# A change to a kernel

A Trainium2 kernel in Tile. Each change is traced through the code before it is run; then its result is given, and at the end why.

## The inputs

From the reference program:

~~~python
D_MODEL = 1024
BATCH = 1
SEQ = 1024
DEPTH = 2
N_MIXERS = 2
N_ATTN_LAYERS = (DEPTH + 1) // 2
N_SGU_LAYERS = DEPTH // 2
N_HEADS = 16
N_KV_HEADS = 4
HEAD_DIM = 64
Q_PER_KV = N_HEADS // N_KV_HEADS
WINDOW = 128
BLOCK = 128
Q_DIM = N_HEADS * HEAD_DIM
KV_DIM = N_KV_HEADS * HEAD_DIM
QKV_DIM = Q_DIM + 2 * KV_DIM
ALIBI_MAX_BIAS = 8.0
CHUNK = 128
SGU_HALF = 3 * D_MODEL
N_SGU_GROUPS = 8
SGU_GROUP_DIM = SGU_HALF // N_SGU_GROUPS
D_FF = 2816
CONV_WIDTH = 3
EPS = 1e-6
kernel_name = "hybrid_swa_sgu_convffn_trunk"
_drawn_inputs = setup_inputs
def setup_inputs(seed: int = 0) -> dict:
    key = jax.random.key(seed)
    ks = jax.random.split(key, 24)
    f32 = jnp.float32
    def nrm(k, shape, scale):
        return jax.random.normal(k, shape, f32) * scale
    nA, nB = N_ATTN_LAYERS, N_SGU_LAYERS
    return {
        "x": nrm(ks[0], (BATCH, SEQ, D_MODEL), 1.0),
        "attn_w_qkv": nrm(ks[1], (nA, D_MODEL, QKV_DIM), D_MODEL ** -0.5),
        "attn_b_qkv": nrm(ks[2], (nA, QKV_DIM), 0.02),
        "attn_sinks": nrm(ks[3], (nA, N_HEADS), 1.0),
        "attn_w_o": nrm(ks[4], (nA, Q_DIM, D_MODEL), Q_DIM ** -0.5),
        "attn_b_o": nrm(ks[5], (nA, D_MODEL), 0.02),
        "sgu_w_in": nrm(ks[6], (nB, D_MODEL, 2 * SGU_HALF), D_MODEL ** -0.5),
        "sgu_ln_g": 1.0 + nrm(ks[7], (nB, SGU_HALF), 0.05),
        "sgu_ln_b": nrm(ks[8], (nB, SGU_HALF), 0.02),
        "sgu_w_s": nrm(ks[9], (nB, N_SGU_GROUPS, CHUNK, CHUNK), CHUNK ** -0.5),
        "sgu_b_s": 1.0 + nrm(ks[10], (nB, N_SGU_GROUPS, CHUNK), 0.05),
        "sgu_w_out": nrm(ks[11], (nB, SGU_HALF, D_MODEL), SGU_HALF ** -0.5),
        "ffn_w_in": nrm(ks[12], (DEPTH, D_MODEL, 2 * D_FF), D_MODEL ** -0.5),
        "ffn_conv_w": nrm(ks[13], (DEPTH, CONV_WIDTH, D_FF), CONV_WIDTH ** -0.5),
        "ffn_conv_b": nrm(ks[14], (DEPTH, D_FF), 0.02),
        "ffn_w_out": nrm(ks[15], (DEPTH, D_FF, D_MODEL), D_FF ** -0.5),
        "norm_mix_pre": 1.0 + nrm(ks[16], (DEPTH, D_MODEL), 0.05),
        "norm_mix_post": 1.0 + nrm(ks[17], (DEPTH, D_MODEL), 0.05),
        "norm_ffn_pre": 1.0 + nrm(ks[18], (DEPTH, D_MODEL), 0.05),
        "norm_ffn_post": 1.0 + nrm(ks[19], (DEPTH, D_MODEL), 0.05),
    }
def setup_inputs(seed=0):
    import zlib
    import numpy as np
    out = dict(_drawn_inputs(seed))
    spreads = {}
    factors = {'sgu_ln_g': 3.713, 'sgu_ln_b': 21.816, 'ffn_conv_b': 3.548, 'sgu_b_s': 4.823}
    for name, (base, spread) in spreads.items():
        noise = np.random.default_rng([zlib.crc32(name.encode()), seed]).standard_normal(out[name].shape)
        drawn = base * np.exp(spread * noise) if base else spread * noise
        out[name] = __import__('jax').numpy.asarray(drawn.astype(out[name].dtype))
    for name, factor in factors.items():
        out[name] = (out[name] * factor).astype(out[name].dtype)
    return out
~~~

## The kernel

This version passes the check below. Parts that the changes do not touch are left out, as marked.

~~~python
from collections import deque
from contextlib import ExitStack
import concourse.bass as bass
import concourse.tile as tile
from concourse import mybir
from concourse.masks import make_identity
from concourse._compat import with_exitstack
F32 = mybir.dt.float32
F32R = mybir.dt.float32r
AF = mybir.ActivationFunctionType
ALU = mybir.AluOpType
P = 128
D = 1024
S = 1024
KC = D // P
NT = S // P
HALF = 512
NHEAD = 16
QD = 1024
KVD = 256
HD = 64
SGH = 3072
NG = 8
DFF = 2816
EPS = 1e-6
NEG = -1.0e30
PLAIN_FFN = 1
PLAIN_V = 1
@with_exitstack
def trunk_kernel(
    ctx: ExitStack,
    tc: tile.TileContext,
    x, w_qkv, b_qkv, sinks, w_o, b_o,
    sw_in, ln_g, ln_b, w_s, b_s, sw_out,
    fw_in, conv_w, conv_b, fw_out,
    n_mix_pre, n_mix_post, n_ffn_pre, n_ffn_post,
    out,
):
    nc = tc.nc
    x = x[0]
    out = out[0]
    const = ctx.enter_context(tc.tile_pool(name="const", bufs=1))
    hp = ctx.enter_context(tc.tile_pool(name="hp", bufs=1))
    accp = ctx.enter_context(tc.tile_pool(name="accp", bufs=NT))
    rawp = ctx.enter_context(tc.tile_pool(name="rawp", bufs=2))
    wp = ctx.enter_context(tc.tile_pool(name="wp", bufs=8))
    tap = ctx.enter_context(tc.tile_pool(name="tap", bufs=8))
    work = ctx.enter_context(tc.tile_pool(name="work", bufs=3))
    xnp = ctx.enter_context(tc.tile_pool(name="xnp", bufs=4))
    gainp = ctx.enter_context(tc.tile_pool(name="gainp", bufs=1))
    tiny = ctx.enter_context(tc.tile_pool(name="tiny", bufs=4))
    dram = ctx.enter_context(tc.tile_pool(name="dram", bufs=1, space=bass.MemoryType.DRAM))
    psum = ctx.enter_context(tc.tile_pool(name="psum", bufs=4, space=bass.MemoryType.PSUM))
    pso = ctx.enter_context(tc.tile_pool(name="pso", bufs=2, space=bass.MemoryType.PSUM))
    pst = ctx.enter_context(tc.tile_pool(name="pst", bufs=2, space=bass.MemoryType.PSUM))
    def mm_bank():
        return psum.tile([P, HALF], F32, name="mm", tag="mm")
    def out_bank():
        return pso.tile([P, HALF], F32, name="ob", tag="ob")
    def tr_bank():
        return pst.tile([P, HALF], F32, name="tb", tag="tb")
    ident = const.tile([P, P], F32, name="ident")
    make_identity(nc, ident)
    mhalf = const.tile([P, NT], F32, name="mhalf")
    nc.gpsimd.memset(mhalf, -0.5)
    def columns(name, rows):
        stage = work.tile([P, D], F32, name="stage", tag="work")
        n = 0
        for r in rows:
            dst = stage[n:n + r.shape[0], :P]
            if len(r.shape) == 3:
                dst = dst.rearrange("r (i d) -> r i d", i=r.shape[1])
            nc.sync.dma_start(out=dst, in_=r)
            n += r.shape[0]
        t = mm_bank()
        nc.tensor.transpose(out=t[:, :n], in_=stage[:n, :P], identity=ident[:n, :n])
        sb = const.tile([P, n], F32, name=name)
        nc.scalar.copy(out=sb, in_=t[:, :n])
        return sb
    cws, lncols = [], []
    def bcast(name, row, n, pool):
        t = pool.tile([P, n], F32, name=name, tag=name)
        nc.sync.dma_start(out=t, in_=row.partition_broadcast(P))
        return t
    def unit(src_aps, shape):
        raw = rawp.tile(shape, F32, name="raw", tag="raw")
        for sl, src in src_aps:
            nc.sync.dma_start(out=raw[sl], in_=src)
        hi = wp.tile(shape, F32R, name="whi", tag="w")
        lo = wp.tile(shape, F32R, name="wlo", tag="w")
        nc.scalar.copy(out=hi, in_=raw)
        nc.vector.tensor_tensor(out=lo, in0=raw, in1=hi.bitcast(F32), op=ALU.subtract)
        return hi, lo
    ALLS = (slice(None),)
    def in_unit(w, col):
        return unit([(ALLS, w[:, col:col + P].rearrange("(c p) n -> p c n", p=P))], [P, KC, P])
    def out_unit(src_aps):
        return unit(src_aps, [P, D])
    def passes(hi, lo, mhi, mlo):
        return ((hi, mhi), (hi, mlo), (lo, mhi))
    def in_proj(wu, h, half, parts=1):
        ps = mm_bank()
        m = HALF // parts
        for i in range(parts):
            cs = slice(i * m, (i + 1) * m)
            n = 0
            for k in range(KC):
                for a, b in passes(*wu, *h[half]):
                    nc.tensor.matmul(ps[:, cs], a[:, k, :], b[:, k, cs], start=n == 0, stop=n == 3 * KC - 1)
                    n += 1
        return ps
    def half_of(i):
        return slice(i * HALF, (i + 1) * HALF)
    def tok(t):
        return slice(t * P, (t + 1) * P)
    def rstd_of(ss, scale, n=1):
        r = tiny.tile([P, n], F32, name="rstd", tag="rstd")
        nc.gpsimd.tensor_scalar(out=r, in0=ss, scalar1=scale, scalar2=EPS, op0=ALU.mult, op1=ALU.add)
        nc.gpsimd.tensor_tensor(out=r, in0=r, in1=mhalf[:, :n], op=ALU.pow)
        return r
    def rms(src, junk):
        ss = tiny.tile([P, 1], F32, name="ss", tag="ss")
        if len(junk.shape) == 3:
            src = src.rearrange("p (k q) -> p k q", q=P)
        nc.scalar.activation(junk, src, AF.Square, accum_out=ss)
        return rstd_of(ss, 1.0 / D)
    def new_half(i):
        return (hp.tile([P, KC, HALF], F32R, name=f"hhi{i}", tag=f"hhi{i}"),
                hp.tile([P, KC, HALF], F32R, name=f"hlo{i}", tag=f"hlo{i}"))
    deferred = deque()
    def poke(keep=0):
        if len(deferred) > keep:
            deferred.popleft()()
    def flush(keep=0):
        while len(deferred) > keep:
            poke(keep)
    def new_xn():
        flush(3)
        return xnp.tile([P, D], F32, name="xn", tag="xn")
    def h_slots(h, t):
        if len(h) == t // 4:
            h.append(new_half(t // 4))
        return [a[:, :, tok(t % 4)] for a in h[t // 4]]
    def pre_norm(xt, xn, g, h, t):
        hhi, hlo = h_slots(h, t)
        r = rms(xt, hlo)
        nc.vector.scalar_tensor_tensor(out=xn, in0=xt, scalar=r, in1=g, op0=ALU.mult, op1=ALU.mult)
        def transposes():
            for q in range(2):
                tp = tr_bank().rearrange("p (k q) -> p k q", q=P)
                ks = slice(4 * q, 4 * q + 4)
                for k in range(4):
                    nc.tensor.transpose(out=tp[:, k, :], in_=xn[:, tok(4 * q + k)], identity=ident)
                nc.scalar.copy(out=hhi[:, ks], in_=tp)
                nc.vector.tensor_tensor(out=hlo[:, ks], in0=tp, in1=hhi.bitcast(F32)[:, ks], op=ALU.subtract)
        deferred.append(transposes)
    class Sub:
        def __init__(self, x_src, x_dst, g_post, g_pre, bias=None):
            self.x_src, self.x_dst = x_src, x_dst
            self.acc = [None] * NT
            self.bias = bias
            self.gpost = bcast("gpost", g_post, D, gainp)
            self.gpre = None if g_pre is None else bcast("gpre", g_pre, D, gainp)
            self.h = []
            self.ss = {}
        def xtile(self, t):
            if self.gpre is not None:
                xt = work.tile([P, D], F32, name="xt", tag="work")
            else:
                if t % 4 == 0:
                    self.xh = [hp.tile([P, 2, D], F32, name="xh", tag=tag) for tag in
                               (("hhi0", "hlo0") if t == 0 else ("hhi1", "hlo1"))]
                xt = self.xh[t // 2 % 2][:, t % 2, :]
            nc.sync.dma_start(out=xt, in_=self.x_src[tok(t), :])
            return xt
        def part(self, chunks, t, nh, ps, begun=False, last=True, y=None, junk=None):
            acc = self.acc[t][:, half_of(nh)]
            n, end = 0, 3 * len(chunks) - 1
            for ahi, alo, whi, wlo in chunks:
                for a, b in passes(ahi, alo, whi, wlo):
                    nc.tensor.matmul(ps, a, b[:, half_of(nh)], start=n == 0 and not begun, stop=n == end,
                                     skip_group_check=begun)
                    n += 1
            nc.vector.tensor_tensor(out=acc, in0=ps, in1=acc, op=ALU.add)
            if last:
                if t not in self.ss:
                    self.ss[t] = tiny.tile([P, 2], F32, name="ss2", tag="ss2")
                src = acc
                if len(junk.shape) == 3:
                    src = acc.rearrange("p (k q) -> p k q", q=P)
                nc.scalar.activation(junk, src, AF.Square, accum_out=self.ss[t][:, nh:nh + 1])
                nc.vector.tensor_tensor(out=y[:, half_of(nh)], in0=acc, in1=self.gpost[:, half_of(nh)], op=ALU.mult)
        def finish(self, t, y, xn=None):
            ss, xt = self.ss[t], self.xtile(t)
            ms = tiny.tile([P, 2], F32, name="ms", tag="ms")
            nc.vector.tensor_scalar(out=ms[:, 0:1], in0=ss[:, 0:1], scalar1=1.0 / D, scalar2=EPS,
                                    op0=ALU.mult, op1=ALU.add)
            nc.vector.scalar_tensor_tensor(out=ms[:, 1:2], in0=ss[:, 1:2], scalar=1.0 / D, in1=ms[:, 0:1],
                                           op0=ALU.mult, op1=ALU.add)
            r = tiny.tile([P, 1], F32, name="rstd", tag="rstd")
            nc.gpsimd.tensor_tensor(out=r, in0=ms[:, 1:2], in1=mhalf[:, :1], op=ALU.pow)
            final = self.gpre is None
            for cs in ([half_of(0), half_of(1)] if final else [slice(0, D)]):
                nc.vector.scalar_tensor_tensor(out=xt[:, cs], in0=y[:, cs], scalar=r, in1=xt[:, cs],
                                               op0=ALU.mult, op1=ALU.add)
                nc.sync.dma_start(out=self.x_dst[tok(t), cs], in_=xt[:, cs])
            if not final:
                pre_norm(xt, xn or new_xn(), self.gpre, self.h, t)
        def add(self, chunks, t, last):
            if self.acc[t] is None:
                self.acc[t] = accp.tile([P, D], F32, name="acc", tag="acc")
                nc.sync.dma_start(out=self.acc[t], in_=self.bias.partition_broadcast(P))
            y = new_xn() if last else None
            for nh in range(2):
                junk = h_slots(self.h, t)[0][:, 4 * nh:4 * nh + 4] if last else None
                self.part(chunks, t, nh, out_bank(), False, last, y, junk)
            if last:
                self.finish(t, y, y)
    def attention(x_src, x_dst, g_in, g_post, g_pre):
        with tc.tile_pool(name="attn", bufs=1) as ap, tc.tile_pool(name="attn2", bufs=2) as ap2, \
                tc.tile_pool(name="aact", bufs=4) as aact:
            h = []
            xts = []
            def load_x(t):
                xt = accp.tile([P, D], F32, name="x0", tag="acc")
                nc.sync.dma_start(out=xt, in_=x_src[tok(t), :])
                xts.append(xt)
            def v_weights(kk):
                return unit([(ALLS, w_qkv[0, half_of(kk), QD + KVD:].rearrange("(c p) n -> p c n", p=P))],
                            [P, 4, KVD])
            load_x(0)
            wv = [v_weights(0)]
            gin = bcast("gpre", g_in, D, gainp)
            pre_norm(xts[0], new_xn(), gin, h, 0)
            wv.append(v_weights(1))
            load_x(1)
            pre_norm(xts[1], new_xn(), gin, h, 1)
            vb = ap.tile([P, KVD], F32, name="vb")
            nc.sync.dma_start(out=vb, in_=b_qkv[0, QD + KVD:].partition_broadcast(P))
            qrow = b_qkv[0, 0:QD].rearrange("(p i r d) -> p r i d", p=2, i=2, r=4)
            cols = columns("att_cols", [b_qkv[0, QD:QD + KVD].rearrange("(c d) -> c d", d=P)] +
                           [qrow[p] for p in range(2)])
            kb = ap.tile([P, 2], F32, name="kb")
            nc.vector.tensor_scalar(out=kb, in0=cols[:, 0:2], scalar1=HD ** -0.5, scalar2=None, op0=ALU.mult)
            sk = bcast("sk", sinks[0], NHEAD, ap)
            dist = ap.tile([P, 2 * P], F32, name="dist")
            nc.gpsimd.iota(dist, pattern=[[-1, 2 * P]], base=P, channel_multiplier=1,
                           allow_small_or_imprecise_dtypes=True)
            nc.gpsimd.affine_select(out=dist, in_=dist, compare_op=ALU.is_ge, fill=-NEG, base=P,
                                    pattern=[[-1, 2 * P]], channel_multiplier=1)
            nc.gpsimd.affine_select(out=dist, in_=dist, compare_op=ALU.is_ge, fill=-NEG, base=-1,
                                    pattern=[[1, 2 * P]], channel_multiplier=-1)
            vt2 = [tap.tile([P, 4, KVD], F32, name="vt", tag="ta") for _ in range(2)]
            vt = [vt2[t // 4][:, t % 4, :] for t in range(NT)]
            def v_proj(t):
                ps = mm_bank()
                hhi, hlo = h[t // 4]
                sl = tok(t % 4)
                n = 0
                for k in range(KC):
                    for a, b in passes(hhi, hlo, *wv[k // 4]):
                        nc.tensor.matmul(ps[:, :KVD], a[:, k, sl], b[:, k % 4, :], start=n == 0, stop=n == 23)
                        n += 1
                nc.vector.tensor_tensor(out=vt[t], in0=ps[:, :KVD], in1=vb, op=ALU.add)
            keys = [[tap.tile([P, S], F32R, name="keys", tag="ta") for _ in range(2)] for _ in range(2)]
            ku, qu = {}, {}
            qs = [tap.tile([P, 2, HALF], F32R, name="qt", tag="ta") for _ in range(2)]
            def side(i):
                return slice(i * HD, (i + 1) * HD)
            def heads(c):
                return 8 * (c // 4) + c % 4, 8 * (c // 4) + 4 + c % 4
            def k_proj(p, half):
                if half == 0:
                    ku[p] = in_unit(w_qkv[0], QD + p * P)
                ps = in_proj(ku[p], h, half)
                kt = ap.tile([P, HALF], F32, name="kt")
                nc.scalar.activation(kt, ps, AF.Identity, bias=kb[:, p:p + 1], scale=HD ** -0.5)
                cs = half_of(half)
                for i in range(2):
                    own, other = side(i), side(1 - i)
                    khi, klo = keys[i]
                    nc.scalar.copy(out=khi[own, cs], in_=kt[own])
                    nc.vector.tensor_tensor(out=klo[own, cs], in0=kt[own], in1=khi.bitcast(F32)[own, cs],
                                            op=ALU.subtract)
                    for z in keys[i]:
                        z = z.bitcast(F32)
                        nc.sync.dma_start(out=z[other, cs], in_=z[own, cs])
            def q_proj(c, half):
                if half == 0:
                    qu[c] = unit([((slice(None), slice(None), slice(i * HD, (i + 1) * HD)),
                                   w_qkv[0, :, hd * HD:(hd + 1) * HD].rearrange("(c p) n -> p c n", p=P))
                                  for i, hd in enumerate(heads(c))], [P, KC, P])
                ps = in_proj(qu[c], h, half)
                lo = ap2.tile([P, HALF], F32R, name="qlo")
                for i in range(2):
                    own, other = side(i), side(1 - i)
                    q = qs[half][:, i, :]
                    nc.scalar.activation(q[own], ps[own], AF.Identity, bias=cols[own, 2 + c:3 + c])
                    nc.vector.scalar_tensor_tensor(out=lo[own], in0=ps[own], scalar=cols[own, 2 + c:3 + c],
                                                   in1=q.bitcast(F32)[own], op0=ALU.add, op1=ALU.subtract)
                    nc.sync.dma_start(out=q.bitcast(F32)[other], in_=lo.bitcast(F32)[own])
            def keys0(b, n):
                return P if 2 * b + n == 0 else 0
            bias, kept = {}, {}
            def scores(c, b):
                p, r = c // 4, c % 4
                if b == 0:
                    bias[c] = ap2.tile([P, 2, 2 * P], F32, name="bias")
                    for i in range(2):
                        nc.vector.tensor_scalar(out=bias[c][:, i, :], in0=dist,
                                                scalar1=-(2.0 ** (-8.0 * (heads(c)[i] + 1) / NHEAD)),
                                                scalar2=None, op0=ALU.mult)
                sp = [tr_bank().rearrange("p (i k) -> p i k", i=2) for _ in range(2)]
                for n in range(2):
                    t = 2 * b + n
                    seen = slice(max(t - 1, 0) * P, (max(t - 1, 0) + 2) * P)
                    for i in range(2):
                        for m, k in enumerate(keys[i]):
                            nc.tensor.matmul(sp[n][:, i, :], qs[b // 2][:, i, tok(t % 4)], k[:, seen],
                                             start=m == 0, stop=m == 1)
                pr = xnp.tile([P, D], F32, name="pr", tag="xn").rearrange("p (i n k) -> p i n k", i=2, n=2)
                mx = tiny.tile([P, 2, 2], F32, name="mx", tag="mx")
                for i in range(2):
                    for n in range(2):
                        k0 = keys0(b, n)
                        nc.vector.tensor_tensor_reduce(
                            out=pr[:, i, n, k0:], in0=sp[n][:, i, :2 * P - k0], in1=bias[c][:, i, k0:],
                            op0=ALU.add, op1=ALU.max, scale=1.0, scalar=NEG, accum_out=mx[:, i, n:n + 1])
                skb = sk[:, 8 * p + r:8 * p + r + 5:4].unsqueeze(2).broadcast_to([P, 2, 2])
                nm = tiny.tile([P, 2, 2], F32, name="nm", tag="nm")
                nc.vector.tensor_tensor(out=mx, in0=mx, in1=skb, op=ALU.max)
                nc.vector.tensor_scalar(out=nm, in0=mx, scalar1=-1.0, scalar2=None, op0=ALU.mult)
                es = tiny.tile([P, 2, 2], F32, name="es", tag="es")
                nc.vector.tensor_tensor(out=es, in0=skb, in1=mx, op=ALU.subtract)
                den = tiny.tile([P, 2, 2], F32, name="den", tag="den")
                nc.scalar.activation(es, es, AF.Exp)
                for i in range(2):
                    for n in range(2):
                        k0 = keys0(b, n)
                        nc.scalar.activation(pr[:, i, n, k0:], pr[:, i, n, k0:], AF.Exp,
                                             bias=nm[:, i, n:n + 1], accum_out=den[:, i, n:n + 1])
                nc.vector.tensor_tensor(out=den, in0=den, in1=es, op=ALU.add)
                nc.vector.reciprocal(out=den, in_=den)
                for i in range(2):
                    for n in range(2):
                        k0 = keys0(b, n)
                        nc.vector.tensor_scalar(out=pr[:, i, n, k0:], in0=pr[:, i, n, k0:],
                                                scalar1=den[:, i, n:n + 1], scalar2=None, op0=ALU.mult)
                return pr
            def values(c, b, pr):
                p = c // 4
                pt = work.tile([P, D], F32, name="pt", tag="work").rearrange("p (n k i q) -> p n k i q", n=2, k=2, i=2)
                for n in range(2):
                    k0 = keys0(b, n) // P
                    tp = mm_bank().rearrange("p (k i q) -> p k i q", k=2, i=2)
                    for kb in range(k0, 2):
                        for i in range(2):
                            nc.tensor.transpose(out=tp[:, kb, i, :], in_=pr[:, i, n, tok(kb)], identity=ident)
                    nc.scalar.copy(out=pt[:, n, k0:], in_=tp[:, k0:])
                po = mm_bank()[:, :2 * P].rearrange("p (n q) -> p n q", n=2)
                steps = [(kb, n, m) for kb, n, m in ((0, 0, 1), (1, 0, 2), (2, 1, 1)) if 2 * b - 1 + kb >= 0]
                for m, (kb, n, w) in enumerate(steps):
                    for i in range(2):
                        own = side(i)
                        probs = pt.rearrange("p n k i q -> p (n k) i q")[:, n + kb:n + kb + w, i, :]
                        vals = vt[2 * b - 1 + kb][:, p * P + i * HD:p * P + (i + 1) * HD]
                        nc.tensor.matmul(po[own, n:n + w], vals, probs, start=m == 0, stop=m == len(steps) - 1,
                                         skip_group_check=True)
                if c % 2 == 0:
                    if b == 0:
                        kept[c] = [wp.tile([P, NT, P], F32R, name="akept", tag="w") for _ in range(2)]
                    ahi, alo = (a[:, 2 * b:2 * b + 2, :] for a in kept[c])
                else:
                    ahi = aact.tile([P, 2, P], F32R, name="ahi", tag="act")
                    alo = aact.tile([P, 2, P], F32R, name="alo", tag="act")
                nc.scalar.copy(out=ahi, in_=po)
                nc.vector.tensor_tensor(out=alo, in0=po, in1=ahi.bitcast(F32), op=ALU.subtract)
                return ahi, alo
            for t in range(2, NT):
                load_x(t)
            def token_tile(t):
                if t + 2 < NT:
                    pre_norm(xts[t + 2], new_xn(), gin, h, t + 2)
                poke()
                v_proj(t)
                if t % 4 == 3:
                    k_proj(0, t // 4)
                    q_proj(0, t // 4)
            first_tiles = (range(NT - 1), (NT - 1,))
            for t in first_tiles[0]:
                token_tile(t)
            cws.extend(columns(f"cw{i}", [conv_w[i].rearrange("k (c d) -> (k c) d", d=P),
                                          conv_b[i].rearrange("(c d) -> c d", d=P)]) for i in range(2))
            lncols.append(columns("lncol", [v[0].rearrange("(c d) -> c d", d=P) for v in (ln_g, ln_b)]))
            sub = Sub(x_src, x_dst, g_post, g_pre, bias=b_o[0])
            items = [(c, b) for c in range(8) for b in range(NT // 2)]
            probs, acts, wo = {}, {}, {}
            LAG = 1
            for i in range(len(items) + LAG + 1):
                if i < len(items):
                    c, b = items[i]
                    if 0 < i < len(first_tiles):
                        for t in first_tiles[i]:
                            token_tile(t)
                    probs[i] = scores(c, b)
                    if c == 3 and b >= 2:
                        k_proj(1, b - 2)
                    if c < 7 and b % 2 == 1:
                        q_proj(c + 1, b // 2)
                j = i - LAG
                if 0 <= j < len(items):
                    acts[j] = values(*items[j], probs.pop(j))
                j -= 1
                if 0 <= j < len(items):
                    c, b = items[j]
                    if b == 0:
                        wo[c] = out_unit([((slice(n * HD, (n + 1) * HD),), w_o[0, hd * HD:(hd + 1) * HD, :])
                                          for n, hd in enumerate(heads(c))])
                    ahi, alo = acts.pop(j)
                    if c % 2 == 0:
                        continue
                    for n in range(2):
                        t = 2 * b + n
                        parts = [(ahi[:, n, :], alo[:, n, :], *wo[c])]
                        if c - 1 in kept:
                            parts.insert(0, tuple(a[:, t, :] for a in kept[c - 1]) + wo[c - 1])
                        sub.add(parts, t, c == 7)
            return sub.h
    H4 = KC // 2
    def sub_(out, a, b, eng=None):
        (eng or nc.vector).tensor_tensor(out=out, in0=a, in1=b, op=ALU.subtract)
    def add_(out, a, b, eng=None):
        (eng or nc.vector).tensor_tensor(out=out, in0=a, in1=b, op=ALU.add)
    class Blocks:
        def __init__(self, h):
            self.h = h
            self.t = {}
        def steps(self):
            (h0, l0), (h1, l1) = self.h
            def f(t):
                return t.bitcast(F32)
            for name, pool, tag in (("T2", tap, "ta"), ("T1", tap, "ta"), ("T3", accp, "acc"), ("T4", accp, "acc")):
                self.t[name] = [[pool.tile([P, 2, HALF], F32R, name=name, tag=tag) for _ in range(2)]
                                for _ in range(2)]
            def split(name, q, t):
                hi, lo = (x[q] for x in self.t[name])
                nc.scalar.copy(out=hi, in_=t)
                sub_(lo, t, f(hi))
            def temp():
                return work.tile([P, 2, HALF], F32, name="tsum", tag="work")
# ... lines 451 to 479 left out
        def __getitem__(self, name):
            if name in self.t:
                hi, lo = self.t[name]
                return lambda k: (hi[k // 2][:, k % 2, :], lo[k // 2][:, k % 2, :])
            half, k0 = {"B11": (0, 0), "B21": (0, H4), "B12": (1, 0), "B22": (1, H4)}[name]
            hi, lo = self.h[half]
            return lambda k: (hi[:, k0 + k, :], lo[:, k0 + k, :])
    TERMS = (("A11", "B11"), ("S2", "T2"), ("A12", "B21"), ("S1", "T1"), ("S3", "T3"), ("S4", "B22"), ("A22", "T4"))
# ... lines 488 to 508 left out
    def pair_unit(w, c0, c1, first=False):
        raws = []
        for col in (c0, c1):
            raw = rawp.tile([P, KC, P], F32, name="raw", tag="raw")
            nc.sync.dma_start(out=raw, in_=w[:, col:col + P].rearrange("(c p) n -> p c n", p=P))
            raws.append(raw)
        sa = xnp.tile([P, 2, H4, P], F32, name="sums", tag="xn")
        sb = xnp.tile([P, 2, H4, P], F32, name="sums", tag="xn")
        def split(src):
            t = wp.tile([P, 2, H4, P], F32R, name="wsum", tag="w")
            nc.scalar.copy(out=t[:, 0], in_=src)
            sub_(t[:, 1], src, t.bitcast(F32)[:, 0])
            return t
# ... lines 522 to 546 left out
    def pair_product(wsum, name, blocks):
        def go(bank, first):
            n = 0
            for k in range(H4):
                for x, y in passes(wsum[:, 0, k, :], wsum[:, 1, k, :], *blocks[name](k)):
                    nc.tensor.matmul(bank, x, y, start=first and n == 0, stop=n == 3 * H4 - 1,
                                     skip_group_check=True)
                    n += 1
        return go
    def pair_chain(ws, blocks, out):
        pu = gainp.tile([P, 2, HALF], F32, name="pu", tag="gpost")
        u2 = gainp.tile([P, 2, HALF], F32, name="u2", tag="gpre")[:, 0]
        a, b, c = out_bank(), mm_bank(), mm_bank()
        yield from chain([pair_product(w, t[1], blocks) for w, t in zip(ws, TERMS)], pu[:, 0], u2, pu[:, 1], a, b, c,
                         out)
    def first_chain(ws, blocks, out, p1):
# ... lines 563 to 570 left out
        u4 = gainp.tile([P, 2, HALF], F32, name="pu", tag="gpost")[:, 0]
        u2 = gainp.tile([P, 2, HALF], F32, name="u2", tag="gpre")[:, 0]
# ... lines 573 to 585 left out
    NPAIR = 6
    AHEAD = 2, 3
    class Group:
        def __init__(self, n, temps, src):
            self.n = n
            self.src = src
            self.A, self.B = [{} for _ in range(n)], [{} for _ in range(n)]
            self.temps = [pool.tile([P, 2, HALF], F32, name="sums", tag=tag) for pool, tag in temps]
        def split(self, src):
            t = wp.tile([P, 2, HALF], F32R, name="osum", tag="w")
            nc.scalar.copy(out=t[:, 0], in_=src)
            sub_(t[:, 1], src, t.bitcast(F32)[:, 0])
            return t
        def operands(self, name, g):
            s1, t2 = (self.temps[g][:, i] for i in range(2))
            x, y = {"P1": ((0, 0), (0, 0)), "P2": ((0, 1), (1, 0)), "P6": ((0, 0), t2), "P5": (s1, (0, 0)),
                    "P7": ((1, 0), (0, 1)), "P3": ((0, 1), (1, 1)), "P4": ((1, 1), (1, 0))}[name]
            return self.A[g][x] if type(x) is tuple else x, self.B[g][y] if type(y) is tuple else y
        def plus(self, dst, src):
            nc.gpsimd.dma_start(out=dst, in_=src, accum_op=ALU.add)
        def sums1(self, g):
            self.plus(self.B[g][0, 0], self.src(g, 0, 1))
            nc.sync.dma_start(out=self.temps[g][:, 1], in_=self.src(g, 1, 1))
        def sums2(self, g):
            A, B, t = self.A[g], self.B[g], self.temps[g]
            self.plus(t[:, 1], B[0, 0])
            sub_(t[:, 0], A[1, 0], A[1, 1])
            sub_(A[1, 0], A[0, 0], A[1, 0])
            sub_(A[0, 0], t[:, 0], A[0, 0])
        def sums3(self, g):
            self.plus(self.B[g][0, 1], self.src(g, 1, 1))
        def sums4(self, g):
            A, B, t = self.A[g], self.B[g], self.temps[g]
            add_(A[0, 1], A[0, 1], A[0, 0])
            self.plus(B[1, 0], t[:, 1])
    class Product:
        def __init__(self, group, name, bank, what=None, done=None, more=None, first=True):
            self.group, self.name, self.bank, self.what, self.done = group, name, bank, what, done
            self.more, self.first = more, first
        def steps(self):
            n = self.group.n
            for g in range(n):
                parts = []
                def prepare(g=g, parts=parts):
                    parts.extend([self.group.split(x) for x in self.group.operands(self.name, g)])
                def go(g=g, parts=parts):
# ... lines 632 to 637 left out
                    for t in range(4):
                        for m, (u, v) in enumerate(passes(ca[:, 0, tok(t)], ca[:, 1, tok(t)], cb[:, 0], cb[:, 1])):
                            nc.tensor.matmul(self.banks[t], u, v, start=self.first and g == 0 and m == 0,
                                             stop=last and self.more is None and m == 2, skip_group_check=True)
                        if last and self.more is not None:
                            self.more(t, self.banks[t])
                    poke()
                    if last and self.done is not None:
                        self.done(self.banks)
                yield prepare, go
    def run_products(products):
        steps = [s for p in products for s in p.steps()]
        n = 0
        def go(i0, i1):
            nonlocal n
            for i in range(i0, i1):
                while n < min(i + AHEAD[i >= 7 * NPAIR - 4] + 1, len(steps)):
                    steps[n][0]()
                    n += 1
                steps[i][1]()
# ... lines 658 to 660 left out
    def out_phase(nchunk, ad, w_out, make_sub):
        with tc.tile_pool(name="junkp", bufs=2) as junkp:
            return out_phase_(nchunk, ad, w_out, make_sub, junkp)
    def out_phase_(nchunk, ad, w_out, make_sub, junkp):
        sub = make_sub()
        n2 = nchunk // 2 - NPAIR - 1
        late, soon = ([tap.tile([P, D], F32, name="raw0", tag="ta") for _ in range(4)] for _ in range(2))
        hs = [[t[:, i] for i in range(4)] for t in
              (hp.tile([P, 4, D], F32, name="raw1", tag=tag) for tag in ("hhi0", "hlo0", "hhi1", "hlo1"))]
        def halves(tiles):
            return [t[:, half_of(i)] for t in tiles for i in range(2)]
        def w_block(j0):
            return lambda g, k, i: w_out[tok(j0 + 2 * g + k), half_of(i)]
        g1 = Group(NPAIR, [(xnp, "xn")] * 4 + [(work, "work")] * 2, w_block(0))
        slots = hs[0] + hs[1] + soon, late + hs[2] + hs[3]
        for k in range(2):
            for g in range(NPAIR):
                a, w = slots[k][2 * g:2 * g + 2]
                nc.sync.dma_start(out=a, in_=ad[2 * g + k])
                nc.sync.dma_start(out=w, in_=w_out[tok(2 * g + k), :])
                for i in range(2):
                    g1.A[g][i, k] = a[:, half_of(i)]
                    g1.B[g][k, i] = w[:, half_of(i)]
        for t in range(NT):
            sub.acc[t] = accp.tile([P, D], F32, name="acc", tag="acc")
        c = {(i, j): [sub.acc[4 * i + t][:, half_of(j)] for t in range(4)] for i in range(2) for j in range(2)}
        def four0():
            return [mm_bank() for _ in range(4)]
        def four1():
            return [out_bank() for _ in range(2)] + [tr_bank() for _ in range(2)]
        def copy_to(dst):
            def f(b):
                for t in range(4):
                    nc.scalar.copy(out=dst[t], in_=b[t])
            return f
        def add_to(dst):
            def f(b):
                for t in range(4):
                    add_(dst[t], b[t], dst[t])
            return f
        def less(dst, src):
            def f(b):
                for t in range(4):
                    sub_(dst[t], b[t], src[t])
            return f
        def from_(dst, src):
            def f(b):
                for t in range(4):
                    sub_(dst[t], src[t], b[t])
            return f
        def both(*fs):
            def f(b):
                for x in fs:
                    x(b)
            return f
        def same(p):
            return lambda: p.banks
# ... lines 718 to 730 left out
        def load(parts):
            for item in list(todo):
# ... lines 733 to 742 left out
                else:
                    nc.sync.dma_start(out=t, in_=w_out[tok(j), half_of(i)])
                    g2.B[g][k, i] = t
        units = [[], []]
        def chunk(g):
            if g >= 4:
                return
            j = nchunk - 2 + g // 2
            raw = rawp.tile([P, D], F32, name="raw", tag="raw")
            nc.sync.dma_start(out=raw, in_=w_out[tok(j), :] if g % 2 else ad[j])
            pool, tag = ((tap, "ta"), (wp, "w"))[g % 2]
            hi, lo = (pool.tile([P, D], F32R, name="ohl", tag=tag) for _ in range(2))
            nc.scalar.copy(out=hi, in_=raw)
            sub_(lo, raw, hi.bitcast(F32))
            units[g // 2] += [hi, lo]
        def part(t, nh, bank, begun=True):
            sub.part([(ahi[:, tok(t)], alo[:, tok(t)], whi, wlo) for ahi, alo, whi, wlo in units], t, nh, bank, begun,
                     True, sub.acc[t], junkp.tile([P, HALF], F32, name="junk"))
        def finish(t):
            sub.finish(t, sub.acc[t])
            poke(1)
        ww = []
        def u1(b):
            for _ in range(2):
                w = work.tile([P, 2, HALF], F32, name="u", tag="work")
                ww.extend(w[:, i] for i in range(2))
            copy_to(ww)(b)
        def u2(b):
            for t in range(4):
                add_(ww[t], b[t], ww[t])
                add_(c[1, 0][t], ww[t], c[1, 0][t])
        def u4(b):
            for t in range(4):
                sub_(ww[t], b[t], ww[t])
                add_(c[0, 1][t], ww[t], c[0, 1][t])
                add_(c[1, 1][t], ww[t], c[1, 1][t])
        def c11(t, b):
            part(t, 0, b)
        def c12(t, b):
            part(t, 1, b)
            finish(t)
        def c22(b):
            from_(c[1, 1], c[1, 1])(b)
            for t in range(4, NT):
                part(t, 1, out_bank() if t % 2 else tr_bank(), False)
        def c21(t, b):
            part(4 + t, 0, b)
            finish(4 + t)
# ... lines 791 to 799 left out
    def run(gen, *background):
        for _ in gen:
            poke()
            for b in background:
                next(b, None)
    def ffn(layer, h, make_sub):
        nfc = DFF // P
        ad = dram.tile([nfc, P, S], F32, name=f"ad{layer}")
        cw = cws[layer]
        gu, uu, gs = {}, {}, {}
        def tap_w(k, j):
            return cw[:, k * nfc + j:k * nfc + j + 1]
        def new_gs(j):
            gs[j] = gsp.tile([P, 2 + S], F32, name="gs")
            nc.gpsimd.memset(gs[j][:, 0:2], 0.0)
        def conv(j, cv, t0, n):
            nc.scalar.activation(cv, gs[j][:, 2 + t0:2 + t0 + n], AF.Copy, scale=tap_w(2, j))
            for k in (1, 0):
                nc.vector.scalar_tensor_tensor(out=cv, in0=gs[j][:, k + t0:k + t0 + n], scalar=tap_w(k, j),
                                               in1=cv, op0=ALU.mult, op1=ALU.add)
            nc.scalar.activation(cv, cv, AF.Gelu_apprx_tanh, bias=tap_w(3, j))
        with tc.tile_pool(name="gsp", bufs=2) as gsp, tc.tile_pool(name="cvp", bufs=4) as cvp:
            def part(j, half, parts):
# ... lines 823 to 829 left out
                cv = cvp.tile([P, HALF], F32, name="cv", tag="cv")
# ... lines 831 to 835 left out
            for j in range(2):
                run(part(j, 0, 2))
            flush()
            blocks = Blocks(h)
            bs = blocks.steps()
# ... lines 841 to 846 left out
            def gate(j, first=False):
                cv = {}
                def cv_of(i, jj):
                    return cv[i, jj] if first and i == 0 else cv[i][:, half_of(jj)]
                def g_out(i, jj, ps, rest):
                    dst = gs[j + i][:, 2 + jj * HALF:2 + (jj + 1) * HALF]
                    if rest is None:
                        nc.scalar.copy(out=dst, in_=ps)
                    else:
                        add_(dst, ps, rest)
                    if first and i == 0:
                        cv[i, jj] = cvp.tile([P, HALF], F32, name="cv", tag="cv")
                        conv(j, cv[i, jj], jj * HALF, HALF)
                    elif i != jj:
                        cv[i] = work.tile([P, S], F32, name="cv", tag="work")
                        conv(j + i, cv[i], 0, S)
                def u_out(i, jj, ps, rest):
                    dst = cv_of(i, jj)
                    if rest is not None:
                        add_(rest, ps, rest)
                        ps = rest
                    nc.vector.tensor_tensor(out=dst, in0=ps, in1=dst, op=ALU.mult)
                    if first and i == 0:
                        nc.sync.dma_start(out=ad[j][:, half_of(jj)], in_=dst)
                    elif i != jj:
                        nc.sync.dma_start(out=ad[j + i], in_=cv[i])
# ... lines 873 to 878 left out
            gc = first_chain(gw, blocks, g_out, cvp.tile([P, HALF], F32, name="p1", tag="cv"))
# ... lines 880 to 882 left out
            uc = first_chain(uw, blocks, u_out, cvp.tile([P, HALF], F32, name="p1", tag="cv"))
# ... lines 884 to 897 left out
    def sgu(h, make_sub):
        nb = SGH // HALF
        nj = SGH // P
        vd = dram.tile([S, SGH], F32, name="vd")
        ad = dram.tile([nj, P, S], F32, name="ads")
        mv = const.tile([P, NT, 2], F32, name="mv")
        rv = const.tile([P, NT], F32, name="rv")
        NQ = HALF // 2
        with tc.tile_pool(name="vsp", bufs=2) as vsp, tc.tile_pool(name="vst", bufs=1) as vst:
            st = vst.tile([P, NT, 2 * nb, 6], F32, name="st")
            for n in range(PLAIN_V):
                wu = []
                for k2 in range(KC // 2):
                    wu.append(unit([(ALLS, sw_in[0, 2 * k2 * P:(2 * k2 + 2) * P, SGH + n * HALF:SGH + (n + 1) * HALF]
                                     .rearrange("(c p) n -> p c n", p=P))], [P, 2, HALF]))
                    if n:
                        if k2 == 0:
                            banks = [mm_bank() for _ in range(4)] + [out_bank() for _ in range(2)] + \
                                [tr_bank() for _ in range(2)]
                        v_part(h, wu[-1], banks, k2, range(NT))
                        for _ in range(6):
                            next(bs, None)
                if n == 0:
                    banks = [mm_bank() for _ in range(4)]
                    for t in range(4):
                        for k2 in range(KC // 2):
                            v_part(h, wu[k2], banks, k2, [t])
                        poke()
                    flush()
                    banks += [out_bank() for _ in range(2)] + [tr_bank() for _ in range(2)]
                    for k2 in range(KC // 2):
                        v_part(h, wu[k2], banks, k2, range(4, NT))
                    blocks = Blocks(h)
                    bs = blocks.steps()
                for t in range(NT):
                    vs = vsp.tile([P, HALF], F32, name="vs")
                    nc.scalar.activation(vs, banks[t], AF.Gelu_apprx_tanh)
                    for i in range(2):
                        nc.vector.bn_stats(out=st[:, t, 2 * n + i, :], in_=vs[:, i * NQ:(i + 1) * NQ])
                    nc.sync.dma_start(out=vd[tok(t), half_of(n)], in_=vs)
            run(bs)
            def raw_block(n, i, k, pool, tag):
                t = pool.tile([P, H4, NQ], F32, name="rawv", tag=tag)
                c = SGH + n * HALF + i * NQ
                nc.sync.dma_start(out=t, in_=sw_in[0, half_of(k), c:c + NQ].rearrange("(c p) n -> p c n", p=P))
                return t
            def split(src):
                hi = wp.tile([P, H4, NQ], F32R, name="vhi", tag="w")
                lo = wp.tile([P, H4, NQ], F32R, name="vlo", tag="w")
                nc.scalar.copy(out=hi, in_=src)
                sub_(lo, src, hi.bitcast(F32))
                return hi, lo
            for n in range(PLAIN_V, nb):
# ... lines 951 to 955 left out
                if first:
                    sums = [xnp.tile([P, H4, NQ], F32, name="sums", tag="xn") for _ in range(2)] + [a21, a12]
                else:
                    sums = [work.tile([P, H4, NQ], F32, name="sums", tag="work") for _ in range(4)]
                ws = weight_sums(a11, a12, a21, a22, *sums, split, first)
                def product(w, name):
                    def go(bank, first):
                        for r in range(2):
                            for q in range(2):
                                m = 0
                                for k in range(H4):
                                    bh, bl = (x[:, tok(2 * r + q)] for x in blocks[name](k))
                                    for x, y in passes(bh, bl, w[0][:, k, :], w[1][:, k, :]):
                                        nc.tensor.matmul(bank[r][:, q * NQ:(q + 1) * NQ], x, y,
                                                         start=first and q == 0 and m == 0, stop=m == 3 * H4 - 1,
                                                         skip_group_check=True)
                                        m += 1
                    return go
                def v_out(r, i, jj, ps, rest, to=None):
                    if rest is None:
                        rest = vsp.tile([P, HALF], F32, name="vs")
# ... lines 977 to 992 left out
                p1 = vsp.tile([P, 2, HALF], F32, name="p1")
                u2 = gainp.tile([P, 2, HALF], F32, name="u2", tag="gpost")
                u4 = gainp.tile([P, 2, HALF], F32, name="u4", tag="gpre")
                go = [product(w, t[1]) for w, t in zip(ws, TERMS)]
                def each(f):
                    for r in range(2):
                        f(r)
                go[0](a, True)
                each(lambda r: nc.scalar.copy(out=p1[:, r], in_=a[r]))
                if first:
                    d = [tr_bank() for _ in range(2)]
                    go[2](a, False)
                    each(lambda r: v_out(r, 0, 0, a[r], None))
# ... lines 1006 to 1021 left out
                each(lambda r: v_out(r, 1, 0, c[r], u2[:, r]))
            for t in range(NT):
                nc.vector.bn_aggr(out=mv[:, t, :], in_=st[:, t, :, :])
            nc.gpsimd.tensor_scalar(out=rv, in0=mv[:, :, 1], scalar1=EPS, scalar2=None, op0=ALU.add)
            nc.gpsimd.tensor_tensor(out=rv, in0=rv, in1=mhalf, op=ALU.pow)
        with tc.tile_pool(name="sgu", bufs=1) as sp, tc.tile_pool(name="wsp", bufs=2) as wsp, \
                tc.tile_pool(name="vnp", bufs=3) as vnp, tc.tile_pool(name="sgp", bufs=3) as sgp:
            lncol = lncols[0]
            ones = sp.tile([P, P], F32, name="ones")
            nc.gpsimd.memset(ones, 1.0)
            def group_weights(g):
                bs = wsp.tile([P, P], F32, name="bs")
                nc.sync.dma_start(out=bs, in_=b_s[0, g].partition_broadcast(P))
                ws = wsp.tile([P, P], F32, name="ws")
                nc.sync.dma_start(out=ws, in_=w_s[0, g])
                nc.gpsimd.affine_select(out=ws, in_=ws, compare_op=ALU.is_ge, fill=0.0, base=0,
                                        pattern=[[-1, P]], channel_multiplier=1)
                tp = tr_bank()
                nc.tensor.transpose(out=tp[:, :P], in_=ws, identity=ident)
                wst = wsp.tile([P, P], F32, name="wst")
                nc.scalar.copy(out=wst, in_=tp[:, :P])
                tp = tr_bank()
                nc.tensor.matmul(tp[:, :P], ones, wst, start=True, stop=True)
                rs = wsp.tile([P, P], F32, name="rs")
                nc.scalar.copy(out=rs, in_=tp[:, :P])
                return wst, rs, bs
            gws, tb = {}, {}
            def need(j):
                for g in range(j // 3, (min(j + 1, nj - 1)) // 3 + 1):
                    if g not in gws:
                        gws[g] = group_weights(g)
            def needs(j):
                yield
                need(j)
                yield
            need(0)
            for j in range(0, nj, 2):
                ws = pair_unit(sw_in[0], j * P, (j + 1) * P)
                ut = {}
                for i in range(2):
                    wst, rs, bs = gws[(j + i) // 3]
                    tb[i] = sgp.tile([P, P], F32, name="tb")
                    nc.vector.scalar_tensor_tensor(out=tb[i], in0=rs, scalar=lncol[:, nj + j + i:nj + j + i + 1],
                                                   in1=bs, op0=ALU.mult, op1=ALU.add)
                def v_norm(i, jj):
                    vn = vnp.tile([P, 4, P], F32, name="vn")
                    nc.sync.dma_start(out=vn, in_=vd[half_of(jj), tok(j + i)].rearrange("(t p) d -> p t d", p=P))
                    for t in range(4):
                        tt = 4 * jj + t
                        nc.gpsimd.tensor_scalar(out=vn[:, t, :], in0=vn[:, t, :], scalar1=mv[:, tt, 0:1],
                                                scalar2=rv[:, tt:tt + 1], op0=ALU.subtract, op1=ALU.mult)
                    return vn
                def u_out(i, jj, ps, rest):
                    if i not in ut:
                        ut[i] = work.tile([P, S], F32, name="ut", tag="work")
# ... lines 1077 to 1081 left out
                    vn = v_norm(i, jj)
                    sv = tr_bank().rearrange("p (t q) -> p t q", t=4)
                    for t in range(4):
                        nc.tensor.matmul(sv[:, t, :], vn[:, t, :], gws[(j + i) // 3][0], start=True, stop=True)
                    nc.vector.scalar_tensor_tensor(out=vn, in0=sv, scalar=lncol[:, j + i:j + i + 1],
                                                   in1=tb[i].unsqueeze(1).broadcast_to([P, 4, P]),
                                                   op0=ALU.mult, op1=ALU.add)
                    nc.vector.tensor_tensor(out=dst, in0=dst, in1=vn.rearrange("p t q -> p (t q)"), op=ALU.mult)
# ... lines 1090 to 1093 left out
    def v_part(h, wu, banks, k2, tiles):
        for t in tiles:
            hhi, hlo = h[t // 4]
            for kk in range(2):
                k = 2 * k2 + kk
                for m, (a, b) in enumerate(passes(hhi, hlo, *wu)):
                    nc.tensor.matmul(banks[t], a[:, k, tok(t % 4)], b[:, kk, :], start=k == 0 and m == 0,
                                     stop=k == KC - 1 and m == 2)
    xs = [dram.tile([S, D], F32, name=f"xs{i}") for i in range(3)]
# ... lines 1103 to 1106 left out
_INS = ["x", "attn_w_qkv", "attn_b_qkv", "attn_sinks", "attn_w_o", "attn_b_o",
# ... lines 1108 to 1110 left out
_OUT = (1, S, D)
def kernel(**inputs):
# ... lines 1113 to 1117 left out
    for name in _INS:
        a = _np.ascontiguousarray(inputs[name])
        arrays[f"in_{name}"] = a
        args.append(nc.dram_tensor(f"in_{name}", a.shape, mybir.dt.from_np(a.dtype), kind="ExternalInput").ap())
    args.append(nc.dram_tensor("out_x", _OUT, F32, kind="ExternalOutput").ap())
# ... lines 1123 to 1127 left out
~~~

## The check

Each version is built for the chip and then run in the instruction-level simulator with its race detector on. The run must end, and the outputs must be finite and agree with the reference within bounds. A version can fail by a data race, a semaphore race, a deadlock, NaN or inf, wrong values, a read of memory that it has not written, or a refusal by the build. The simulator fills memory that was never written with NaN and refuses most reads of bytes that still belong to an earlier tile. Tile gives a tile its slot at its first write; tiles of one tag take their slots in the order in which the code first writes them, while other ready work may be reordered; a deadlock over slots is found when the kernel is built.

## Change 1, to the kernel above

~~~diff
--- before.py
+++ after.py
@@ -26,6 +26,7 @@
 NEG = -1.0e30
 PLAIN_FFN = 1
 PLAIN_V = 1
+START = 32
 @with_exitstack
 def trunk_kernel(
     ctx: ExitStack,
@@ -229,9 +230,13 @@
                 return unit([(ALLS, w_qkv[0, half_of(kk), QD + KVD:].rearrange("(c p) n -> p c n", p=P))],
                             [P, 4, KVD])
             load_x(0)
+            gin = bcast("gpre", g_in, D, gainp)
             wv = [v_weights(0)]
-            gin = bcast("gpre", g_in, D, gainp)
+            tb = tr_bank()
+            for i in range(START):
+                nc.tensor.transpose(out=tb[:, tok(i % 4)], in_=ident, identity=ident)
             pre_norm(xts[0], new_xn(), gin, h, 0)
+            flush()
             wv.append(v_weights(1))
             load_x(1)
             pre_norm(xts[1], new_xn(), gin, h, 1)
@@ -381,7 +386,7 @@
             def token_tile(t):
                 if t + 2 < NT:
                     pre_norm(xts[t + 2], new_xn(), gin, h, t + 2)
-                poke()
+                flush(1)
                 v_proj(t)
                 if t % 4 == 3:
                     k_proj(0, t // 4)
~~~

### Trace

1. Hunks in order.
 - Hunk 1 adds the constant `START = 32`.
 - Hunk 2 moves `gin = bcast("gpre", g_in, D, gainp)` ahead of `wv = [v_weights(0)]`. It takes one `tr_bank()` (pool `pst`, tag "tb", 2 slots, one bank each) and writes it with 32 transposes of `ident` into four 128-column ranges. It then adds `flush()` after the first `pre_norm`.
 - Hunk 3 turns `poke()` in `token_tile` into `flush(1)`.

2. Does the moved `gin` keep its consumers? Its tag is "gpre" in `gainp` with bufs=1, and no other "gpre" tile is written earlier. `v_weights(0)` uses rawp "raw" and wp "w", so the two share no slot. The first reader is `pre_norm(xts[0], ..., gin, ...)`, still after the DMA. Only the DMA issue order on SP changes.

3. Are the new transposes legal? `out=tb[:, tok(i % 4)]` is [128,128] F32 in PSUM, with i%4 giving columns 0, 128, 256, 384, ending at 512 = HALF. One F32 bank is 2 KiB, so each write stays in it. `in_=ident` and `identity=ident` are F32 [P,P] in SBUF, the form used by `tp[:, k, :]` with F32 `xn`. `ident` is written by `make_identity(nc, ident)` before; Tile orders the PE read behind that write.

4. Are 32 writes to one bank with no reader a race? All are TensorE with the full 128-row tile, not different row tiles; the Trainium skill's PSUM page says matmuls start and complete in program order, so PSUM writes land in issue order. Columns repeat every 4, a same-engine overwrite. A transpose accumulates nothing needed later, and each later group begins with start=True or is another transpose. The bits left set matter only to a matmul without start.

5. Does the never-read tile `tb` block its slot? A release depends on all accessors, here the 32 transposes. The first real `transposes()` takes two tr_banks for q=0,1: q=0 gets slot 1, q=1 gets slot 0 after the 32 transposes end. They depend only on `ident`, so no cycle forms. Does the closure's name `tb` clash? In `attention` it is a local; `sgu` has its own `tb` dict, another function. Inside `attention`, the nested functions shown use `tp`, `sp`, `po`. No capture appears.

6. Does `flush()` at that point work? `pre_norm` for t=0 appends one closure; `flush(0)` loops `poke(0)`, popping it. The closure reads `xn` (written by scalar_tensor_tensor) and writes `hhi[:, ks]`, `hlo[:, ks]`. `hlo` was the junk of `rms`: Square on ScalarE, then the DVE subtract overwrites it; Tile tracks that WAW. `h[0]` exists through `h_slots`. The closure captures its own `xn`, `hhi`, `hlo`, as locals of that `pre_norm` call.

7. Before the change, at `token_tile(0)`: deferred held [0,1], then 2 appended, poke popped 0, and v_proj(0) followed. Now: deferred after the prologue is [1]; token_tile(0) appends 2, giving [1,2]; `flush(1)` pops 1, leaving [2]. `v_proj(0)` reads h tile 0, already transposed.
 - t=1: append 3, pop 2, leaving [3]; v_proj(1) reads tile 1, done.
 - t=3: append 5, pop 4, leaving [5]. `k_proj(0, 0)` and `q_proj(0, 0)` read tiles 0..3, all done.
 - t=5: append 7, pop 6, leaving [7].
 - t=6: `t + 2 < NT` is false; deferred is [7], and `flush(1)` pops nothing. v_proj(6) reads tile 6, done.
 
8. At t=7: the last call comes at i=1 in the items loop, `for t in first_tiles[i]`. Deferred is still [7]; `flush(1)` requires `len(deferred) > 1`, and len is 1, so nothing pops. `v_proj(7)` then emits matmuls with `a[:, k, sl]` from `h[1]`, sl = tok(3), before any code has written its transposes. Could another poke come between? `scores`, `columns` and `Sub.__init__` contain none; `new_xn` calls only `flush(3)`. The `scores` region is partly marked as left out, yet its printed body shows no poke. In the old code t=6 popped 6... checked by count: old state after t=5 is [6,7], t=6 pops 6, t=7 pops 7, so there v_proj(7) was served.

9. What do the bytes of tile 7 hold then? `hlo[:, :, tok(3)]` of half 1 got the junk squares from `rms`; `hhi[:, :, tok(3)]` of half 1 was never written. hp "hhi1" is at its first tile, so the bytes are unwritten. `passes(hhi, hlo, ...)` reads hhi first. `k_proj(0,1)` and `q_proj(0,1)` also read all 512 columns of half 1. Tracing orders nothing for them, since the writer is traced later.

10. Weighing: slots and banks close. The leftover closure for tile 7 is certain on every schedule: the first v_proj(7) matmul reads unwritten `hhi`. The forecast is a read of never-written memory, with NaN as its next effect.

Verdict before the run: it reads memory that it has not written, or goes out of bounds (chance of passing: 3 in 100).

### Result

The version read memory that it had not written, or went out of bounds.

~~~text
RuntimeError: Attempt to read data for sbuf tensor hhi1_333 (id: 52) accessed memory that's uninitialized
~~~

## Trying a fix

Step 8 found it: `flush(1)` leaves tile 7's closure queued at t=7. `hhi1_333` is the `hhi1` tile of `new_half(1)`, whose last 128 columns `v_proj(7)` reads unwritten. The last call must empty the queue; earlier calls may still keep one closure.

~~~diff
--- before.py
+++ after.py
@@ -387,5 +387,5 @@
                 if t + 2 < NT:
                     pre_norm(xts[t + 2], new_xn(), gin, h, t + 2)
-                flush(1)
+                flush(1 if t + 1 < NT else 0)
                 v_proj(t)
                 if t % 4 == 3:
~~~

For t=0 to 6 the change's early transposes stay as they are, leaving [7]. At t=7 `flush(0)` runs tile 7's closure before `v_proj(7)`, `k_proj(0, 1)` and `q_proj(0, 1)`, the place where the old `poke()` ran it. The queue is then empty, as before the change. The extra `tr_bank()` may change which of the two slots later tiles get; nothing printed depends on which slot a tile gets. Chance of passing: 92 in 100.

The patched version passed the check.

The run confirms that emptying the queue at t=7 removes the read; the patched version was not run on a chip. This cures the fault and takes back no part of the change, but tile 7's transposes keep no lead: they are still traced just before `v_proj(7)`. Draining to zero at t=6 would also do. The moved `gin`, the 32 transposes and the first `flush()` were not tested one by one.

## Why change 1 failed

A tile's transposes must be traced before the code that reads it; a reader traced earlier gets no order behind them. In the code, `deferred` runs a closure only when something pops it. What protected these lines was the unconditional `poke()`, which popped on trips that append nothing. A chip would be harmed too, since the projections would take whatever bytes SBUF held (not run).

The trace in hindsight. Step 8 decided it: with one closure queued, `flush(1)` pops nothing at t=7. The counts of step 7 hold on recount.

A false statement stands in step 8: "The `scores` region is partly marked as left out". No omission mark stands inside `attention`, and the body of `scores` is printed whole without a poke, so the finding did not rest on unseen lines. Step 4 is too wide where it says "each later group begins with start=True": in `product` of `sgu`, `start=first and q == 0 and m == 0` lets the columns of q=1 begin without it, after a start at q=0 has cleared the written-bits of the whole bank. The patched run met no fault from this.

The message names neither the reader nor the token tile; that closure 7 is the missing one comes from the queue count. The patched version keeps the 32 start transposes, the moved `gin` and the added `flush()` and passes, which agrees with steps 2 to 6 as far as the simulator shows.

To carry over. When a change turns one unconditional pop per trip into draining down to a kept count, run the queue through the trips that append nothing, and check that the last item is traced before its reader.
